# A change to a kernel

A Trainium2 kernel in Tile. Each change is traced through the code before it is run; then its result is given, and at the end why.

## The inputs

From the reference program:

~~~python
D_MODEL = 1024
BATCH = 1
SEQ = 1024
DEPTH = 1
D_PLE = 256
CONV_WIDTH = 4
NORM_EPS = 1e-6
RG_WIDTH = D_MODEL // 2
RG_BLOCKS = 8
RG_BLOCK = RG_WIDTH // RG_BLOCKS
RG_C = 8.0
GDN_HEADS = 8
GDN_DK = 128
GDN_DV = 128
GDN_KEY = GDN_HEADS * GDN_DK
GDN_VAL = GDN_HEADS * GDN_DV
GDN_CHUNK = 64
S5_WIDTH = D_MODEL // 2
S5_GROUP = 16
S5_GROUPS = S5_WIDTH // S5_GROUP
S5_STATE = 64
D_MIX = RG_WIDTH + GDN_VAL + S5_WIDTH
N_IN = 2 * RG_WIDTH + 2 * GDN_KEY + 2 * GDN_VAL + 2 * GDN_HEADS + 2 * S5_WIDTH
kernel_name = 'hymba_style_rglru_gdn_s5_hybrid'
_first_inputs = setup_inputs
_narrow_inputs = setup_inputs
~~~

The reference program's inputs, by name, type and shape:

~~~text
x: float32 [1, 1024, 1024]
p: float32 [1, 1, 1024, 256]
norm_g: float32 [1, 1024]
w_in: float32 [1, 1024, 6160]
rg_conv_w: float32 [1, 4, 512]
rg_conv_b: float32 [1, 512]
rg_w_a: float32 [1, 8, 64, 64]
rg_b_a: float32 [1, 512]
rg_w_x: float32 [1, 8, 64, 64]
rg_b_x: float32 [1, 512]
rg_lambda: float32 [1, 512]
gdn_conv_w: float32 [1, 4, 3072]
gdn_a_log: float32 [1, 8]
gdn_dt_bias: float32 [1, 8]
gdn_norm_g: float32 [1, 128]
s5_a_re: float32 [1, 32, 64]
s5_a_im: float32 [1, 32, 64]
s5_b_re: float32 [1, 32, 64, 16]
s5_b_im: float32 [1, 32, 64, 16]
s5_c_re: float32 [1, 32, 16, 64]
s5_c_im: float32 [1, 32, 16, 64]
s5_d: float32 [1, 512]
s5_log_dt: float32 [1, 32]
s5_w_glu: float32 [1, 512, 512]
s5_b_glu: float32 [1, 512]
w_out: float32 [1, 2048, 1024]
ple_norm_g: float32 [1, 1024]
ple_w_gate: float32 [1, 1024, 1024]
ple_w_proj: float32 [1, 256, 1024]
final_norm_g: float32 [1024]
~~~

## The kernel

This version passes the check below. Parts that the changes do not touch are left out, as marked.

~~~python
from contextlib import ExitStack
from inspect import isgenerator
import numpy as np
import concourse.bacc as bacc
import concourse.bass as bass
import concourse.tile as tile
from concourse import bass_utils, mybir
F32 = mybir.dt.float32
F32R = mybir.dt.float32r
AF = mybir.ActivationFunctionType
ALU = mybir.AluOpType
PSUM = bass.MemoryType.PSUM
DMA = "dma"
# ... lines 14 to 16 left out
P = 128
S = 1024
D = 1024
KB = D // P
NT = S // P
EPS = 1e-6
HEADS = 8
# ... lines 24 to 26 left out
SLOTS = dict(raw=2, cy=1, kT=4, dec=2, AT=3, qT=2, AQ=2, vn=2, sz=2, XT=2, kd=1, on=1, sA=1, sW=1)
class Task:
    def __init__(self, gen, lane, room, ready, prio, after):
        self.gen, self.lane, self.room, self.ready, self.prio, self.after, self.done = gen, lane, room, ready, prio, after, False
        self.name = gen.__name__
class Trunk:
# ... lines 33 to 35 left out
    def __init__(self, tc, ins, out, dbg=None):
        self.tc, self.nc, self.i, self.out = tc, tc.nc, ins, out
        self.dbg_aps = dbg or {}
        self.tasks, self.count, self.last = [], 0, {}
# ... lines 40 to 43 left out
        self.hleft, self.drains, self.cybusy, self.rawbusy = [4, 4], [], [], []
# ... lines 45 to 47 left out
    def pin(self, ins):
        prev = self.last.get(ins.engine)
# ... lines 50 to 52 left out
        self.last[ins.engine] = ins.name
# ... lines 54 to 82 left out
    def account(self):
        code = self.nc.cur_bb.bb.instructions
        last = 0.0
        for ins in code[self.seen:]:
# ... lines 87 to 96 left out
            for w, t, r in acc:
                m = self.mem.get(t.name)
                if m is None:
                    m = self.mem[t.name] = {}
                    if hasattr(t, "tag"):
# ... lines 102 to 105 left out
                        old.append(t.name)
# ... lines 107 to 137 left out
            last = max(last, end + (0.91 if unit == DMA else 0.25))
        self.seen = len(code)
        self.late = max(self.late, last)
        return last
# ... lines 142 to 155 left out
        return sum(p is pool for p, _ in self.open.values()) + n <= self.bufs[pool]
    def spawn(self, gen, lane, prio=1, after=(), room=None):
        t = Task(gen, lane, room, self.account(), prio, tuple(after))
        self.tasks.append(t)
        self.tasks.sort(key=lambda z: z.prio)
        return t
    def step(self, t):
# ... lines 163 to 166 left out
        t.after = ()
# ... lines 168 to 173 left out
        except StopIteration:
            t.done = True
# ... lines 176 to 178 left out
    def when(self, t):
        if not all(a.done for a in t.after):
# ... lines 181 to 205 left out
    def need(self, *tasks):
        self.wait(lambda: all(t.done for t in tasks))
    def slot(self, tag, shape, name, dtype=F32):
        return self.wk.tile(shape, dtype, name=name, tag=tag, bufs=SLOTS[tag])
# ... lines 210 to 231 left out
        I = mybir.dt.int32
# ... lines 233 to 258 left out
    def norm_x(self, hpool, sp, startup):
# ... lines 260 to 262 left out
        gb = self.slot("kd", [P, D], "gb")
        next(startup)
        xt, there = [], []
        for t, tag in enumerate(("dec", "dec", "AT", "AT", "raw", "raw", "qT", "qT")):
            xt.append(self.slot(tag, [P, D], "xt"))
            self.account()
            nc.sync.dma_start(out=xt[t], in_=self.i["x"][t * P:(t + 1) * P, :])
            there.append(self.account())
# ... lines 271 to 314 left out
    def take(self, key):
        self.need(self.wtask[key])
# ... lines 317 to 323 left out
    def psum(self):
        self.need(*self.drains[-2:-1])
        return self.psp.tile([P, 512], F32, name="pp")
    def project(self, blk, evac, room=None, then=None):
        whi, wlo = self.take(blk)
        for half in range(2):
# ... lines 330 to 337 left out
            self.drains.append(self.spawn(self.drain(ps, evac, half), "a", -1, self.drains[-1:], room))
            if then:
                then(half)
    def project_conv(self, blk, wconv, bias, act=None):
# ... lines 342 to 344 left out
        self.rawbusy.append(lambda: all(t.done for t in out))
# ... lines 346 to 365 left out
        self.project(blk, evac, lambda: all(t.done for t in busy),
                     lambda half: out.append(self.spawn(conv(half), "v", 1, self.drains[-1:])))
        self.cybusy = list(out)
        return y, raw, out
    def gates(self, pool, keep):
# ... lines 371 to 385 left out
        bT = self.slot("kT", [32, S], "baT")
# ... lines 387 to 475 left out
        self.grow = self.dram.tile([HEADS, S], F32, name="grow")
        nc.sync.dma_start(out=self.grow.rearrange("h (t i) -> (h t) i", t=NT), in_=gr)
        self.gc = gc
    def decay(self, h):
# ... lines 480 to 491 left out
        nc.sync.dma_start(out=self.dec[h], in_=gb.rearrange("p t i -> p (t i)"))
# ... lines 493 to 507 left out
    def rg_tile(self, i, after):
        xr, raw, cv = self.project_conv(i, self.rcw[:, i, :], self.rcb[:, i:i + 1])
        box = []
        t = self.spawn(self.rg_post(i, xr, raw, box), "pe", after=cv + after, room=self.psa)
        self.cybusy = [t]
        self.rawbusy[-1] = lambda: t.done
        return t, box
    def rg_gate(self, i, box):
        sg = self.slot("sz", [P, S], "rsg")
        self.project(4 + i, lambda ps, half, sl: self.nc.scalar.activation(out=sg[:, sl], in_=ps, func=AF.Silu))
        box.extend((self.drains[-1], sg))
    def rg_post(self, i, xr, raw, box):
        nc = self.nc
        r = self.slot("dec", [P, S], "rr")
        gi = self.slot("dec", [P, S], "rgi")
        H = [slice(0, 512), slice(512, 1024)]
        for w in range(2):
            ps = []
            for half in range(2):
                yield "pe", self.psa
                ps.append(self.ps(self.psa, [P, 512]))
# ... lines 529 to 555 left out
        yield "v", lambda: box and box[0].done
        sg = box[1]
# ... lines 558 to 592 left out
    def s5_base(self, keep, pool):
# ... lines 594 to 596 left out
        are = self.load(pool, "s5_a_re", sh)
# ... lines 598 to 653 left out
        pr, pi = wide[:, :, 0:9], wide[:, :, 9:18]
        v.memset(pr[:, :, 0:1], 1.0)
        v.memset(pi[:, :, 0:1], 0.0)
        v.tensor_tensor(out=pr[:, :, 1], in0=er, in1=cs, op=m)
        v.tensor_copy(out=pi[:, :, 1], in_=im)
        tp1, tp2 = wide[:, :, 18:22], wide[:, :, 22:26]
        for n in (1, 2, 4):
            bc = lambda a: a[:, :, n:n + 1].to_broadcast([P, 32, n])
            self.cmul(v, pr[:, :, n + 1:2 * n + 1], pi[:, :, n + 1:2 * n + 1], pr[:, :, 1:n + 1], pi[:, :, 1:n + 1],
                      bc(pr), bc(pi), tp1[:, :, :n], tp2[:, :, :n])
# ... lines 664 to 669 left out
        for j in range(8):
            l = 7 - j
            cpy(Aq[H0, :, j], pr[H0, :, l])
            cpy(Aq[H1, :, j], pi[H1, :, l])
            ng(Bq[H0, :, j], pi[H0, :, l])
            cpy(Bq[H1, :, j], pr[H1, :, l])
            if j % 2:
                yield
        cpy(Ag[H0], pr[H0])
        ng(Ag[H1], pi[H1])
        ng(Bg[H0], pi[H0])
        ng(Bg[H1], pr[H1])
# ... lines 682 to 696 left out
    def s5_tables(self, i, pool, tabs):
# ... lines 698 to 700 left out
        gs = slice(8 * i, 8 * i + 8)
        bre, bim, cre, cim = (self.load(pool, n, [P, 8, 16], self.i[n][:, gs, :]) for n in
# ... lines 703 to 708 left out
        G = self.slot("kT", [P, 8, 8, 16], "s_G")
        kr, ki = (a[:, gs].unsqueeze(2).to_broadcast(sh) for a in self.s5k)
        Aq, Bq, Ag, Bg = (a[:, gs, :] for a in self.s5p)
# ... lines 712 to 730 left out
        QT = self.slot("kT", [P, 8, P], "s_QT")
# ... lines 732 to 744 left out
        v.tensor_copy(out=C[:, :, 0], in_=c8[:, gs])
        v.tensor_copy(out=Sn[:, :, 0], in_=s8[:, gs])
# ... lines 747 to 755 left out
        for q in range(2):
            pool_ = (self.psc, self.pso)[q]
            yield "pe", lambda: part.done and part.ready <= self.now and self.room(pool_)
# ... lines 759 to 765 left out
        tabs.extend((QT, Kp, Gf, C, Sn, R8[:, gs]))
# ... lines 767 to 769 left out
    def s5_in(self, i, tables, tabs, box, outs):
# ... lines 771 to 774 left out
        t = self.spawn(self.s5_post(i, uP, tabs), "d", 0, tables + self.drains[-1:])
        outs.append(self.spawn(self.s5_out(i, uP, box), "d", 1, outs[-1:] + [t], lambda: len(box) > 0))
        return t
    def s5_gate(self, i):
# ... lines 779 to 786 left out
        sv = self.spawn(save(), "d", 1, self.drains[-1:])
        self.rawbusy.append(lambda: sv.done)
    def s5_post(self, i, uP, tabs):
# ... lines 790 to 796 left out
        U = self.slot("kd", sh, "s_U")
# ... lines 798 to 849 left out
        for q in range(2):
            yield "pe", lambda: shifted.done and self.room(self.psg)
# ... lines 852 to 862 left out
    def s5_out(self, i, uP, box):
        nc = self.nc
        f = lambda a: a.rearrange("p g k -> p (g k)")
        Yc = box[0].tile([P, 8, P], F32, name="s_Yc", bufs=1)
# ... lines 867 to 873 left out
    def gdn_setup(self, cp):
# ... lines 875 to 877 left out
        self.adiag = self.dram.tile([HEADS, 4, NT, 32, 32], F32, name="adiag")
        self.xdiag = self.dram.tile([HEADS, 4, NT, 32, 32], F32, name="xdiag")
        self.decs = 0
        self.hd = [dict() for _ in range(HEADS)]
    def load_dec(self, h):
        yield "d", lambda: self.decs < SLOTS["dec"]
        self.decs += 1
        dec = self.slot("dec", [P, NT, P], "dec")
        self.nc.sync.dma_start(out=dec, in_=self.dec[h].rearrange("p (t i) -> p t i", t=NT))
        return dec
    def k_proj(self, h):
        nc, d = self.nc, self.hd[h]
        kT = d["kT"] = self.slot("kT", [P, S], "kT")
        def act(y, raw, sl):
            nc.scalar.activation(out=kT[:, sl], in_=y[:, sl], func=AF.Silu)
            yield
        y, raw, cv = self.project_conv(16 + h, self.gcw[:, 8 + h, :], None, act)
        d["k"] = self.spawn(self.k_post(h, cv), "d", after=cv[:1] + [self.decays[h]] + ([self.hd[h - 3]["levels"]] if h >= 3 else []))
    def sums(self, src, cv):
        nc = self.nc
        ss = self.tiny.tile([P, NT], F32, name="ss", bufs=2)
        for q in range(2):
            yield "pe", lambda: cv[q].done and cv[q].ready <= self.now and self.room(self.psg)
# ... lines 901 to 914 left out
    def k_post(self, h, cv):
        nc, d = self.nc, self.hd[h]
        kT = d["kT"]
        hs = slice(h * NT, (h + 1) * NT)
        dec = yield from self.load_dec(h)
        ps = yield from self.sums(kT, cv)
# ... lines 921 to 928 left out
        AT = d["AT"] = self.slot("AT", [P, NT, P], "AT")
        for q in range(2):
            pt = yield from self.products(kT, kT, q)
            self.open[pt.name][1] = 4
            yield "v"
            for k in range(4):
                t = 4 * q + k
                nc.vector.scalar_tensor_tensor(out=AT[:, t, :], in0=pt[:, k, :], scalar=bp[:, t:t + 1],
                                               in1=dec[:, t, :], op0=ALU.mult, op1=ALU.mult)
                if k == 1:
                    yield
        self.decs -= 1
# ... lines 941 to 944 left out
    def solve(self, h0):
# ... lines 946 to 965 left out
    def q_proj(self, h):
        nc, d = self.nc, self.hd[h]
# ... lines 968 to 973 left out
    def q_post(self, h, cv):
        nc, d = self.nc, self.hd[h]
        dec = yield from self.load_dec(h)
# ... lines 977 to 979 left out
        AQ = d["AQ"] = self.slot("AQ", [P, NT, P], "AQ")
        for q in range(2):
            pt = yield from self.products(d["kT"], d["qT"], q)
            yield "v"
            nc.vector.tensor_tensor(out=AQ[:, 4 * q:4 * q + 4, :], in0=pt, in1=dec[:, 4 * q:4 * q + 4, :], op=ALU.mult)
        self.decs -= 1
    def v_proj(self, h):
        nc, d = self.nc, self.hd[h]
# ... lines 988 to 993 left out
    def v_post(self, h, y):
        nc, d = self.nc, self.hd[h]
# ... lines 996 to 1005 left out
    def z_proj(self, h):
        nc, d = self.nc, self.hd[h]
        sz = d["sz"] = self.slot("sz", [P, S], "sz")
        self.project(32 + h, lambda ps, half, sl: nc.scalar.activation(out=sz[:, sl], in_=ps, func=AF.Silu))
        d["z"] = self.drains[-1]
    def levels(self, h):
        nc, gp, d = self.nc, self.gp, self.hd[h]
        a = nc.scalar
        AT = d["AT"]
        XT = d["XT"] = self.slot("XT", [P, NT, P], "XT")
# ... lines 1016 to 1061 left out
    def chain(self, h):
        nc, gp, d = self.nc, self.gp, self.hd[h]
        v, a = nc.vector, nc.scalar
        kT, qT, AQ, XT, vn, bp = (d[k] for k in ("kT", "qT", "AQ", "XT", "vn", "bp"))
        on = d["on"] = self.slot("on" if h % 2 else "kd", [P, NT, P], "on")
        so = d["so"] = gp.tile([P, NT], F32, name="so", bufs=2)
        Sm = None
        for t in range(NT):
            hc = h * NT + t
            sl = slice(t * P, (t + 1) * P)
            R = vn[:, 0, :]
            if t:
                p1 = self.ps(self.psc, [P, P])
                self.mm(out=p1, lhsT=kT[:, sl], rhs=Sm, start=True, stop=True)
            po = self.ps(self.pso, [P, 2, P], 2 if t else 1)
            if t:
                self.mm(out=po[:, 1, :], lhsT=qT[:, sl], rhs=Sm, start=True, stop=True)
            if t < NT - 1:
                pk = self.ps(self.psa, [P, P])
                self.tr(out=pk, in_=kT[:, sl], identity=self.ident)
            if t:
                yield "v"
                R = gp.tile([P, P], F32, name="R", bufs=2)
                v.scalar_tensor_tensor(out=R, in0=p1, scalar=self.negc[:, hc:hc + 1], in1=vn[:, t, :],
                                       op0=ALU.mult, op1=ALU.add)
                oi = gp.tile([P, P], F32, name="oi", bufs=2)
                a.activation(out=oi, in_=po[:, 1, :], func=AF.Copy, scale=self.egc[:, hc:hc + 1])
            if t < NT - 1:
                kd = gp.tile([P, P], F32, name="kd", bufs=2)
                a.activation(out=kd, in_=pk, func=AF.Copy, scale=self.ekd[:, hc:hc + 1])
            yield "pe", self.psc
            p2 = self.ps(self.psc, [P, P])
            self.mm(out=p2, lhsT=XT[:, t, :], rhs=R, start=True, stop=True)
            yield "v"
            V = gp.tile([P, P], F32, name="V", bufs=2)
            v.tensor_scalar(out=V, in0=p2, scalar1=bp[:, t:t + 1], scalar2=None, op0=ALU.mult)
            yield "pe", self.psc
            if t < NT - 1:
                p3 = self.ps(self.psc, [P, P])
                self.mm(out=p3, lhsT=kd, rhs=V, start=True, stop=True)
            self.mm(out=po[:, 0, :], lhsT=AQ[:, t, :], rhs=V, start=True, stop=True)
            yield "v"
            if t < NT - 1:
                So, Sm = Sm, gp.tile([P, P], F32, name="Sm", bufs=2)
                if t == 0:
                    v.tensor_copy(out=Sm, in_=p3)
                else:
                    v.scalar_tensor_tensor(out=Sm, in0=So, scalar=self.egl[:, hc:hc + 1], in1=p3,
                                           op0=ALU.mult, op1=ALU.add)
            self.spawn(self.chain_out(h, t, po, oi if t else None), "v", 0)
            yield "pe", lambda: self.room(self.psc) and self.room(self.pso) and self.room(self.psa)
    def chain_out(self, h, t, po, oi):
        nc, gp, d = self.nc, self.gp, self.hd[h]
        on = d["on"]
        if t == 0:
            nc.vector.tensor_copy(out=on[:, 0, :], in_=po[:, 0, :])
        else:
            nc.vector.tensor_tensor(out=on[:, t, :], in0=oi, in1=po[:, 0, :], op=ALU.add)
        yield "a"
        sq = gp.tile([P, P], F32, name="osq", bufs=1)
        nc.scalar.activation(out=sq, in_=on[:, t, :], func=AF.Square, accum_out=d["so"][:, t:t + 1])
        d["out"] = t
    def finish(self, h):
        nc, gp, d = self.nc, self.gp, self.hd[h]
        v = nc.vector
        on, so, sz = d["on"], d["so"], d["sz"]
        r = gp.tile([P, NT], F32, name="orr", bufs=2)
        yield "v", lambda: d["out"] == NT - 1
        v.scalar_tensor_tensor(out=r, in0=so, scalar=1.0 / 128, in1=d["cq"], op0=ALU.mult, op1=ALU.add)
        r = self.rsqrt(gp, r, NT, "or")
        szv = sz.rearrange("p (t i) -> p t i", t=NT)
        for q in range(2):
            yield "v"
            ts = slice(4 * q, 4 * q + 4)
            v.tensor_tensor(out=on[:, ts, :], in0=on[:, ts, :], in1=r[:, ts].unsqueeze(2).to_broadcast([P, 4, P]),
                            op=ALU.mult)
            yield "pe", self.psa
            pt = self.ps(self.psa, [P, 4, P])
            self.transpose4(on.rearrange("p t i -> p (t i)"), q, pt)
            yield "v"
            v.scalar_tensor_tensor(out=szv[:, ts, :], in0=pt, scalar=self.gng[:, 0:1], in1=szv[:, ts, :],
# ... lines 1143 to 1149 stand in the diff
            prev = [hd[h - 1]["chain"]] if h else []
            d["chain"] = self.spawn(self.chain(h), "pe", 0, [d["levels"], d["q"], d["v"]] + prev,
                                    lambda: self.room(self.psc) and self.room(self.pso) and self.room(self.psa))
            d["fin"] = self.spawn(self.finish(h), "v", 1, [d["chain"], d["z"]])
            if h + 3 < HEADS:
                self.need(*prev)
                self.k_proj(h + 3)
                if h % 2 == 0:
                    hd[h + 2]["solve"] = hd[h + 3]["solve"] = self.spawn(self.solve(h + 2), "d", 2, [hd[h + 2]["k"], hd[h + 3]["k"]])
            if h + 1 < HEADS:
                n = hd[h + 1]
                n["levels"] = self.spawn(self.levels(h + 1), "g", 1, [n["solve"], d["levels"]] + prev)
                self.need(*prev)
# ... lines 1163 to 1169 stand in the diff
            for l, r in ((ah, bh), (ah, bl), (al, bh)):
                self.fill(out=ps, lhsT=l, rhs=r, start=(n == 0), stop=(n == last))
                n += 1
# ... lines 1173 to 1178 stand in the diff
            hi, lo = self.slot(ta, [P, S], "gzh", F32R), self.slot(tb, [P, S], "gzl", F32R)
# ... lines 1180 to 1187 stand in the diff
            z = self.slot("cy", [P, S], "gz")
            nc.sync.dma_start(out=z, in_=self.zd[i])
            g = self.slot("sz", [P, S], "gg")
            nc.sync.dma_start(out=g, in_=self.sgd[i])
            yield "g"
            nc.gpsimd.tensor_tensor(out=g, in0=g, in1=z, op=ALU.mult)
            box.append(g)
        def post(i, sig, box):
            nc.vector.tensor_tensor(out=sig, in0=sig, in1=box[0].rearrange("p (j c) -> p c j", c=P), op=ALU.mult)
            yield "d"
            nc.sync.dma_start(out=self.mix[12 + i], in_=sig.rearrange("p c j -> p (c j)"))
        t = []
        for i in range(4):
            wh, wl = self.take(("g", i))
# ... lines 1202 to 1208 stand in the diff
                self.mm3(ps, [((wh[:, k, :], wl[:, k, :]), (zs[k][0][:, sl], zs[k][1][:, sl])) for k in range(4)])
# ... lines 1210 to 1216 stand in the diff
        self.ppd = self.dram.tile([S, D], F32, name="ppd")
        H = [slice(0, 512), slice(512, 1024)]
        raws, hl = {}, {}
        tags = iter((("vn", "vn"), ("XT", "XT"), ("sz", "sz"), ("on", "sA")))
        src = ("pT", "ple_w_proj")
        for n in range(2):
            for k in range(2):
                raws[n, k] = self.slot("kT", [P, S], "praw")
                a, b = next(tags)
                hl[n, k] = self.slot(a, [P, S], "ph", F32R), self.slot(b, [P, S], "pl", F32R)
        def part(half, n, k):
            r, (hi, lo) = raws[n, k][:, H[half]], (z[:, H[half]] for z in hl[n, k])
            nc.scalar.copy(out=hi, in_=r)
            e, lane = (nc.gpsimd, "g") if half else (nc.vector, "v")
            yield lane
            e.tensor_tensor(out=lo, in0=r, in1=hi.bitcast(F32), op=ALU.subtract)
        parts = {}
        for half, n in ((0, 0), (0, 1), (1, 1), (1, 0)):
            for k in range(2):
                nc.sync.dma_start(out=raws[n, k][:, H[half]], in_=self.i[src[n]][k * P:(k + 1) * P, H[half]])
                parts[half, n, k] = self.spawn(part(half, n, k), "a", 0)
            if (half, n) != (0, 0):
                yield
        def save(ps, t, nh, o):
            nc.scalar.copy(out=o[:, H[nh]], in_=ps)
            if nh:
                yield "g"
                nc.gpsimd.dma_start(out=self.ppd[t * P:(t + 1) * P, :], in_=o)
            yield
        yield
        for t in range(NT):
            tl = slice(t * P, (t + 1) * P)
            o = self.slot("AQ", [P, D], "po")
            for nh in range(2):
                self.need(*(parts[z, n, k] for k in range(2) for z, n in ((t // 4, 0), (nh, 1))))
                ps = self.psum()
                self.mm3(ps, [((hl[0, k][0][:, tl], hl[0, k][1][:, tl]), (hl[1, k][0][:, H[nh]], hl[1, k][1][:, H[nh]]))
                              for k in range(2)])
                self.drains.append(self.spawn(save(ps, t, nh, o), "a", -1, self.drains[-1:]))
    def wstream(self):
        nc = self.nc
        items = [("o", nh, k) for nh in range(2) for k in self.korder] + [("g", n2, k) for n2 in range(2) for k in range(KB)]
        for n, key in enumerate(items):
            yield "d", lambda: self.wused + 16 > n and n < len(self.ws) + 2
            w = self.i["w_out" if key[0] == "o" else "ple_w_gate"]
            raw = self.slot("raw", [P, 512], "wsr")
            nc.sync.dma_start(out=raw, in_=w[key[2] * P:(key[2] + 1) * P, 512 * key[1]:512 * key[1] + 512])
            hl = self.fr.tile([P, 2, 512], F32R, name="ws", bufs=16)
            self.spawn(self.split_late(raw, hl, key, self.ws), "a", 1)
    def split_late(self, raw, hl, key, store):
        nc = self.nc
        nc.scalar.copy(out=hl[:, 0, :], in_=raw)
        yield "v"
        nc.vector.tensor_tensor(out=hl[:, 1, :], in0=raw, in1=hl[:, 0, :].bitcast(F32), op=ALU.subtract)
        store[key] = hl
    def mstream(self):
        nc = self.nc
        n = 0
        for nh in range(2):
            for g in range(2):
                for k in self.korder:
                    yield "d", lambda: self.mused + 3 > n and n < len(self.ms) + 2 and (k != 4 + HEADS - 1 or self.hd[HEADS - 1]["fin"].done)
                    raw = self.slot("dec", [P, 512], "mr")
                    nc.sync.dma_start(out=raw, in_=self.mix[k, :, 512 * g:512 * g + 512])
                    m = self.slot("AT", [P, 2, 512], "mhl", F32R)
                    self.spawn(self.split_late(raw, m, (nh, g, k), self.ms), "a", 1)
                    n += 1
    def until(self, store, key):
        self.wait(lambda: key in store)
        return store[key]
    def out_proj(self):
        nc = self.nc
        self.h = [self.slot(t, [P, D], "h") for t in ("qT", "qT", "AQ", "AQ", "vn", "vn", "XT", "XT")]
        sets = [[(self.psp, "pp")] * 2 + [(self.psg, "pg")] * 2,
                [(self.psa, "pg")] * 2 + [(self.psc, "pc"), (self.pso, "po")]]
        def add(tt, sl, ps, nh):
            xt = self.slot("cy", [P, 512], "fx")
            nc.sync.dma_start(out=xt, in_=self.i["x"][tt * P:(tt + 1) * P, sl])
            yield "v"
            nc.vector.tensor_tensor(out=self.h[tt][:, sl], in0=ps, in1=xt, op=ALU.add)
# ... lines 1297 to 1303 left out
        for nh in range(2):
            sl = slice(512 * nh, 512 * nh + 512)
            for g in range(2):
                if n >= 2:
                    self.need(*adds[4 * n - 8:4 * n - 4])
# ... lines 1309 to 1320 left out
                for t in range(4):
                    adds.append(self.spawn(add(4 * g + t, sl, ps[t], nh), "d", 0, adds[-1:]))
# ... lines 1323 to 1336 left out
    def ple_transpose(self, t):
        ta, tb = ("kT", "kT") if t % 2 else ("sA", "sW")
# ... lines 1339 to 1342 left out
    def stream_setup(self):
        self.ws, self.ms, self.wused, self.mused = {}, {}, 0, 0
        self.norms, self.hT, self.hs = {}, {}, {}
        self.korder = list(range(3 + HEADS)) + [12, 13, 14, 15, 3 + HEADS]
    def ple_gains(self):
        nc = self.nc
        self.plg = self.slot("kT", [P, D], "plg")
        nc.sync.dma_start(out=self.plg, in_=self.i["ple_norm_g"].partition_broadcast(P))
        self.fng = self.slot("kT", [P, D], "fng")
        nc.sync.dma_start(out=self.fng, in_=self.i["final_norm_g"].partition_broadcast(P))
    def ple(self, sp):
        nc = self.nc
        def fetch(t, box):
            pp = self.slot("dec", [P, D], "fpp")
            nc.sync.dma_start(out=pp, in_=self.ppd[t * P:(t + 1) * P, :])
            box.append(pp)
            yield
        def gated(t, gt, box, sl):
            e, lane = (nc.vector, "v") if t == NT - 1 else (nc.gpsimd, "g")
            yield lane
            e.tensor_tensor(out=gt[:, sl], in0=gt[:, sl], in1=box[0][0][:, sl], op=ALU.mult)
# ... lines 1364 to 1366 left out
            nc.scalar.activation(out=gt[:, sl], in_=self.h[t][:, sl], func=AF.Square,
                                 accum_out=box[1][:, sl.start // 512:sl.start // 512 + 1])
        def post(t, ss2):
            ht = self.h[t]
            r2 = sp.tile([P, 1], F32, name="fs2", bufs=2)
            nc.vector.tensor_tensor(out=r2, in0=ss2[:, 0:1], in1=ss2[:, 1:2], op=ALU.add)
            r2 = self.rstd_of(sp, r2, 1.0 / D, EPS, 1, "fr2")
            yield
            for sl in ([slice(0, D)] if t < NT - 1 else [slice(0, 512), slice(512, D)]):
                nc.vector.scalar_tensor_tensor(out=ht[:, sl], in0=ht[:, sl], scalar=r2[:, 0:1], in1=self.fng[:, sl],
                                               op0=ALU.mult, op1=ALU.mult)
                yield "d"
                nc.sync.dma_start(out=self.out[t * P:(t + 1) * P, sl], in_=ht[:, sl])
                yield "v"
        posts = []
        for t in range(NT):
            box = []
            f = self.spawn(fetch(t, box), "d", 1, posts[-2:-1])
            self.until(self.hT, t)
            if t + 2 < NT:
                self.spawn_norm(t + 2)
            th, tlo = self.hT[t]
            if t >= 2:
                self.need(posts[t - 2])
            gt = self.slot("on" if t % 2 else "kd", [P, D], "fgt")
            ss2, parts = sp.tile([P, 2], F32, name="fss2", bufs=2), []
            for n2 in range(2):
                sl = slice(512 * n2, 512 * n2 + 512)
                wg = [self.until(self.ws, ("g", n2, k)) for k in range(KB)]
                ps = self.psum()
                self.mm3(ps, [((th[:, k, :], tlo[:, k, :]), (wg[k][:, 0, :], wg[k][:, 1, :])) for k in range(KB)])
                self.drains.append(self.spawn(self.drain(ps, lambda ps, half, sl, gt=gt: nc.scalar.activation(
                    out=gt[:, sl], in_=ps, func=AF.Sigmoid), n2), "a", -1, self.drains[-1:]))
                parts.append(self.spawn(gated(t, gt, (box, ss2), sl), "d", 0, [f] + self.drains[-1:]))
            posts.append(self.spawn(post(t, ss2), "v", 0, parts))
            if t + 2 < NT:
                self.spawn_transpose(t + 2)
        self.need(*posts)
    def build(self):
        tc, nc = self.tc, self.nc
        with ExitStack() as st:
            E = st.enter_context
            self.stack = st
            self.dram = E(tc.tile_pool(name="dram", bufs=1, space=DRAM))
            self.mix = self.dram.tile([16, P, S], F32, name="mix")
            cp = E(tc.tile_pool(name="const", bufs=1))
            self.tiny = cp
            self.wk = E(tc.tile_pool(name="wk", bufs=1))
            self.consts(cp)
            self.psp = E(tc.tile_pool(name="psp", bufs=2, space=PSUM))
            self.psg = E(tc.tile_pool(name="psg", bufs=2, space=PSUM))
            self.psa = E(tc.tile_pool(name="psa", bufs=2, space=PSUM))
            self.psc = E(tc.tile_pool(name="psc", bufs=1, space=PSUM))
            self.pso = E(tc.tile_pool(name="pso", bufs=1, space=PSUM))
            hst = ExitStack()
            self.wp = E(tc.tile_pool(name="wp", bufs=2, side="right"))
            hp = hst.enter_context(tc.tile_pool(name="hn", bufs=1, side="right"))
            self.names = {self.psp: "pp", self.psg: "pg", self.psa: "pg", self.psc: "pc", self.pso: "po"}
            self.bufs = {self.psp: 2, self.psg: 2, self.psa: 2, self.psc: 1, self.pso: 1}
            order = [dict(x=0, e=4, s=40, g=44)[z] + i for z, i in ORDER] + [16, 17, 18, 8, 24, 32]
            for h in range(HEADS - 1):
                order += ([19 + h] if h + 3 < HEADS else []) + [9 + h, 25 + h, 33 + h]
            order += [("g", i) for i in range(4)]
            self.follow = dict(zip(order, order[1:]))
            self.ud = self.dram.tile([4, P, 8, P], F32, name="ud")
            self.yd = self.dram.tile([4, P, 8, P], F32, name="yd")
            self.zd = self.dram.tile([4, P, S], F32, name="zd")
            self.sgd = self.dram.tile([4, P, S], F32, name="sgd")
            self.dec = self.dram.tile([HEADS, P, S], F32, name="dec")
            with ExitStack() as s5s:
                s5k = s5s.enter_context(tc.tile_pool(name="s5k", bufs=1))
                p1 = s5s.enter_context(tc.tile_pool(name="p1s", bufs=1))
                sbs = ExitStack()
                sb = sbs.enter_context(tc.tile_pool(name="s0", bufs=1))
                base = self.spawn(self.s5_base(s5k, sb), "d", BASE)
                self.step(base)
                startup = self.ple_proj()
                self.norm_x(hp, cp, startup)
                self.fetch(order[0])
                g = self.spawn(self.gates(sb, cp), "d", GATES)
                self.s5d = self.load(s5k, "s5_d", [P, 4])
                tabs, tiles, outs, box, self.shifted = [[] for _ in range(4)], [], [], [], set()
                tables = [self.spawn(self.s5_tables(0, p1, tabs[0]), "d", TAB, [base])]
                for _ in startup:
                    pass
                self.need(base)
                self.rg_setup(cp)
                rg, dec = [g], []
                self.decays = dec
                for kind, i in ORDER:
                    if kind == "s":
                        self.need(*outs[:-1])
                        if i < 3:
                            tables.append(self.spawn(self.s5_tables(i + 1, p1, tabs[i + 1]), "d", 2, tables[-1:] + tiles[-1:]))
                        tiles.append(self.s5_in(i, [tables[i]] + tiles[-1:], tabs[i], box, outs))
# ... lines 1462 to 1471 stand in the diff
                            sbs.close()
                            box.append(s5s.enter_context(tc.tile_pool(name="s5y", bufs=1)))
                self.gdn_setup(cp)
                for h in range(HEADS):
# ... lines 1476 to 1496 stand in the diff
                self.need(prep)
                self.glu(zs, bg)
                self.out_proj()
                self.ple(cp)
def layout(x, norm_g, w_in, rg_lambda, gdn_a_log, gdn_dt_bias, **kw):
    a = {k: np.asarray(v) for k, v in kw.items()}
    o = {}
    o["x"] = np.asarray(x)[0]
    o["norm_g"] = np.asarray(norm_g)[0]
    w = np.asarray(w_in)[0]
    big = np.concatenate([w[:, :5120], w[:, 5136:]], axis=1)
    o["w_blk"] = big.reshape(KB, P, 48, P).transpose(2, 1, 0, 3)
    o["w_ba"] = w[:, 5120:5136].reshape(KB, P, 16).transpose(1, 0, 2)
    o["rg_lambda"] = np.asarray(rg_lambda)[0].reshape(4, P).T
    o["gdn_a_log"] = np.asarray(gdn_a_log)[0]
    o["gdn_dt_bias"] = np.asarray(gdn_dt_bias)[0]
    o["rg_conv_w"] = a["rg_conv_w"][0].reshape(4, 4, P).transpose(2, 1, 0)
    for n in ("rg_conv_b", "rg_b_a", "rg_b_x", "s5_d"):
        o[n] = a[n][0].reshape(4, P).T
    for n in ("rg_w_a", "rg_w_x"):
        o[n] = a[n][0].reshape(4, 2, 64, 64)
    dup = lambda z: np.concatenate([z, z], axis=0)
    o["s5_log_dt"] = a["s5_log_dt"][0]
    for n in ("s5_a_re", "s5_a_im"):
        o[n] = dup(a[n][0].T)
    for n in ("s5_b_re", "s5_b_im"):
        o[n] = dup(a[n][0].transpose(1, 0, 2))
    for n in ("s5_c_re", "s5_c_im"):
        o[n] = dup(a[n][0].transpose(2, 0, 1))
    o["gdn_conv_w"] = a["gdn_conv_w"][0].reshape(4, 24, P).transpose(2, 1, 0)
    o["gdn_norm_g"] = a["gdn_norm_g"][0].reshape(P, 1)
    o["s5_w_glu"] = a["s5_w_glu"][0].reshape(4, P, 4, P).transpose(2, 1, 0, 3)
    o["s5_b_glu"] = a["s5_b_glu"][0].reshape(4, P).T
    o["pT"] = a["p"][0, 0].T
    for n in ("w_out", "ple_norm_g", "ple_w_gate", "ple_w_proj"):
        o[n] = a[n][0]
    o["final_norm_g"] = a["final_norm_g"]
    return {k: np.ascontiguousarray(v) for k, v in o.items()}
_NC = None
def program(shapes):
    nc = bacc.Bacc("TRN2", target_bir_lowering=False, num_devices=1)
    ins = {n: nc.dram_tensor("in_" + n, s, F32, kind="ExternalInput").ap() for n, s in shapes.items()}
    out = nc.dram_tensor("out_y", (S, D), F32, kind="ExternalOutput").ap()
    with tile.TileContext(nc) as tc:
        Trunk(tc, ins, out).build()
    nc.compile()
    return nc
def kernel(**inputs):
    a = layout(**inputs)
    nc = program({k: v.shape for k, v in a.items()})
    r = bass_utils.run_bass_kernel_spmd(nc, [{"in_" + k: v for k, v in a.items()}], core_ids=[0])
    return r.results[0]["out_y"].reshape(1, S, D)
~~~

## The check

Each version is built for the chip and then run in the instruction-level simulator with its race detector on. The run must end, and the outputs must be finite and agree with the reference within bounds. A version can fail by a data race, a semaphore race, a deadlock, NaN or inf, wrong values, a read of memory that it has not written, or a refusal by the build. The simulator fills memory that was never written with NaN and refuses most reads of bytes that still belong to an earlier tile. Tile gives a tile its slot at its first write; tiles of one tag take their slots in the order in which the code first writes them, while other ready work may be reordered; a deadlock over slots is found when the kernel is built.

## Change 1, to the kernel above

~~~diff
--- before.py
+++ after.py
@@ -1143,7 +1143,7 @@
                                    op0=ALU.mult, op1=ALU.mult)
         yield "d"
         nc.sync.dma_start(out=self.mix[4 + h], in_=sz)
-    def gdn(self):
+    def gdn(self, zs):
         hd = self.hd
         for h in range(HEADS):
             d = hd[h]
@@ -1163,7 +1163,10 @@
                 self.q_proj(h + 1)
                 self.v_proj(h + 1)
                 self.need(*([hd[h - 1]["fin"]] if h else self.decays))
+                if h == HEADS - 2:
+                    prep = self.spawn(self.glu_prep(zs), "d", 0)
                 self.z_proj(h + 1)
+        return prep
     def mm3(self, ps, pairs):
         n, last = 0, 3 * len(pairs) - 1
         for (ah, al), (bh, bl) in pairs:
@@ -1173,6 +1176,8 @@
     def glu_prep(self, zs):
         nc = self.nc
         for k, (ta, tb) in enumerate((("kT", "kT"), ("sA", "sW"), ("vn", "XT"), ("qT", "AQ"))):
+            yield "d", lambda: self.decs < SLOTS["dec"] and (self.hd[7]["solve"], self.hd[6]["chain"])[k > 1].done
+            self.decs += 1
             z = self.slot("dec", [P, S], "gz")
             nc.sync.dma_start(out=z, in_=self.zd[k])
             yield "a"
@@ -1180,8 +1185,8 @@
             nc.scalar.copy(out=hi, in_=z)
             yield "v"
             nc.vector.tensor_tensor(out=lo, in0=z, in1=hi.bitcast(F32), op=ALU.subtract)
+            self.decs -= 1
             zs.append((hi, lo))
-            yield "d"
     def glu(self, zs, bg):
         nc = self.nc
         def pre(i, box):
@@ -1202,7 +1207,7 @@
             self.need(*t[-2:-1])
             sig = self.slot("kT" if i % 2 else "kd", [P, P, 8], "gs")
             box = []
-            pr = self.spawn(pre(i, box), "d", 1, t[-1:])
+            pr = self.spawn(pre(i, box), "d", 0, t[-1:])
             for half in range(2):
                 sl = slice(512 * half, 512 * half + 512)
                 ps = self.psum()
@@ -1210,7 +1215,7 @@
                 self.drains.append(self.spawn(self.drain(ps, lambda ps, half, sl, i=i, sig=sig: nc.scalar.activation(
                     out=sig[:, :, 4 * half:4 * half + 4].rearrange("p c j -> p j c"),
                     in_=ps.rearrange("p (j c) -> p j c", c=P), func=AF.Sigmoid, bias=bg[:, i:i + 1]), half), "a", -1, self.drains[-1:]))
-            t.append(self.spawn(post(i, sig, box), "v", 1, self.drains[-1:] + [pr]))
+            t.append(self.spawn(post(i, sig, box), "v", 0, self.drains[-1:] + [pr]))
         return t
     def ple_proj(self):
         nc = self.nc
@@ -1462,10 +1467,11 @@
                     elif kind == "g":
                         self.s5_gate(i)
                     elif kind == "x":
-                        self.need(*rg[1:])
+                        last = rg[1:]
                         t, gate = self.rg_tile(i, rg)
                         rg = [g, t]
                     else:
+                        self.need(*last)
                         self.rg_gate(i, gate)
                         if i == 0:
                             self.need(g, base)
@@ -1476,21 +1482,20 @@
                     dec.append(self.spawn(self.decay(h), "d", 1 if h < 3 else 2, dec[-2:-1] + rg if h < 3 else dec[-2:]))
                 self.k_proj(0)
                 self.k_proj(1)
+                self.k_proj(2)
                 self.need(*tiles, *outs)
             with tc.tile_pool(name="gdn", bufs=1) as self.gp:
                 hd = self.hd
                 bg = self.load(cp, "s5_b_glu", [P, 4])
                 hd[0]["solve"] = hd[1]["solve"] = self.spawn(self.solve(0), "d", 2, [hd[0]["k"], hd[1]["k"]])
-                self.k_proj(2)
                 hd[0]["levels"] = self.spawn(self.levels(0), "g", 1, [hd[0]["solve"]])
                 self.q_proj(0)
                 self.v_proj(0)
                 self.z_proj(0)
-                self.gdn()
+                zs = []
+                prep = self.gdn(zs)
                 hst.close()
                 self.fr = st.enter_context(tc.tile_pool(name="fr", bufs=1, side="right"))
-                zs = []
-                prep = self.spawn(self.glu_prep(zs), "d", 0)
                 self.stream_setup()
                 self.spawn(self.wstream(), "d", 1, [prep])
                 self.spawn(self.mstream(), "d", 1, [prep])
~~~

### Trace

1. The diff, in order.
   - `gdn` takes `zs`, spawns `glu_prep(zs)` at h = 6, and returns `prep`.
   - `glu_prep` gains a wait before each k on `self.decs` and on `hd[7]["solve"]` or `hd[6]["chain"]`. It counts its "dec" tile in `decs` and drops the trailing `yield "d"`. Tags: dec, kT, sA, sW, vn, XT, qT, AQ.
   - `glu`: `pre` and `post` go from priority 1 to 0.
   - Build loop: the wait on the previous `rg_post` moves from the "x" branch to the "e" branch, through the name `last`. Tags: raw, cy, dec, sz.
   - `k_proj(2)` moves before `need(*tiles, *outs)` and the gdn pool. Tags: kT, AT, dec, raw, cy.
   - `zs` is created before `gdn`, and the later spawn goes.

2. Names. `prep` is bound at h = 6, inside `if h + 1 < HEADS`, so the return at h = 7 finds it. `hd[7]["solve"]` is set at h = 4 (h + 3 = 7, h even). `hd[6]["chain"]` is set at the head of the h = 6 trip. The lambda reads `k` while the generator stands at that k. `self.decs` comes from `gdn_setup`. `last` is bound at an "x" before its "e", since `gate` is bound there too. All close.

3. Does the "dec" count stay right? `load_dec` waits for `self.decs < SLOTS["dec"]`, which is 2, and adds one. `glu_prep` waits on the same bound, adds one, writes z by DMA, reads it in the ACT copy and the DVE subtract, then subtracts one. It waits on no head while holding the count. The maximum is 2 tiles in 2 slots. `mstream`, which takes "dec" without the counter, is spawned after `prep`. `k_post(7)` precedes `solve(6)`, which serves both heads, and `q_post(7)` can only share the count. This closes.

4. Does k = 0 steal a live kT slot? There are four slots, and at h = 6 the last holders are heads 4, 5, 6 and 7. `self.need(*([hd[h - 1]["fin"]] ...))` with h = 6 needs `fin` of head 5, which comes after chain 5, which follows chain 4. The readers of kT for 4 and 5 are therefore already issued. `hd[7]["solve"].done` follows `hd[7]["k"]`, so head 7's kT has been written first. hi and lo take the slots of heads 4 and 5, while 6 and 7 keep theirs. Closed by the `need` and the solve gate.

5. k = 1 takes sA and sW, one slot each. The printed earlier user is `ple_proj`'s "on"/"sA" pair. The body of `solve` is left out, but solve(6) is the last solve, and the gate waits for it. Whether `levels` also takes these tags is in left-out lines.

6. k = 2 and 3 take vn, XT, qT and AQ, two slots each. The gate is `hd[6]["chain"].done`, and chain reads all four of head 6's tiles. Head 7 needs one slot of each and `prep` one of each. If the `prep` tile is first written before head 7's, it gets head 5's or 6's slot, and head 7 gets the other; if after, it gets head 6's. Two holders fit two slots in both orders, so no cycle arises. `zs` receives four pairs, in order k = 0..3, before `self.need(prep)` ends.

7. Does `glu` meet a held slot now that it may start earlier? sig for i = 0 takes "kd", last held by head 6's `on`. `finish(6)` reads it, and no `need` names that task before `glu`. Were the Sigmoid drain written ahead of `chain_out(6)`'s Square on ACT, the queue would block. ScalarE is strict FIFO in the Trainium skill's PSUM page. Against that, k = 2 and k = 3 of `prep` each start after chain 6. Each passes through a DMA load, an ACT copy and a DVE subtract; the DMA page gives about 2 µs fixed per transfer. Then 12 matmuls precede the first drain, and `chain_out` has priority 0. `finish(6)` has several µs to be issued. The scheduling lines are left out; the margin looks ample but is not enforced.

8. sig for i = 1 takes kT of head 6, whose chain is issued. For i = 3, `self.need(*t[-2:-1])` has finished t[1], so sig of i = 1 is free even while head 7 holds its own. The priority changes alter only order; `post` still follows `pr` and the drain. Closed.

9. Removed wait before "x". For x of tile i + 1, `project_conv` reaches its evacuations with `lambda: all(t.done for t in busy)`, and `rg_tile` has set `cybusy = [t]`. If `busy` is that list, as the printed lambda suggests, the single cy slot is not rewritten before the previous `rg_post` ends. `rg_post` is spawned with `after=cv + after`, where `after` is `[g, t]`, so its two "dec" tiles follow the earlier pair. Could the earlier `rg_post` lack its gate? It waits on `box[0].done`, filled by its "e". The passing code waited for that task at the next "x", so "e" came earlier in ORDER. Its gate drain also stands before the new drains in the chain. `rawbusy[-1]` covers raw. In the "e" branch, `need(*last)` precedes the new sz tile. No cycle shows.

10. `k_proj(2)` earlier. The weight order `[16, 17, 18, 8, 24, 32]` has block 18 next, which agrees. Does `k_post(2)` touch `self.gp` before it exists? Its printed head uses only `nc` and `d`; `sums` uses `self.tiny`; posts 0 and 1 could already run there. AT has three slots for heads 0, 1 and 2.

11. kT under that move: k0, k1 and k2 hold three, leaving one for `s_G` and `s_QT` of S5 tile 3. QT3 alone fits. If `s5_tables(3)` had not yet written its tiles, G and QT with three k tiles would make five, and k0 is freed only by chain 0 after `need(*tiles, *outs)`. That task is spawned at "s" of i = 2, after tables[2] and tiles[1]. The "s" of i = 3 needs `outs[:-1]`, so outs[1] and with it tiles[1] are done. Two k projections, each of two psum halves, and the first half of the third follow before k2's activation is first written. The tables are very likely issued by then. ORDER, the lane code and the AT users in S5 are left out, so this remains a possible, unproven deadlock.

12. Weighing. Tile orders the data accesses, including reads of `self.zd`, so races have no opening. The remaining risk is a slot cycle: kT with k2 (step 11) first, then kd (step 7). Neither follows from printed lines. The riskiest new access is `glu_prep`'s write into head tags during heads 6 and 7, closed by `(self.hd[7]["solve"], self.hd[6]["chain"])[k > 1].done` and the `need` on head 5's `fin`. The forecast is a pass, with deadlock as the main alternative.

Verdict before the run: it passes the check (chance of passing: 70 in 100).

### Result

The version deadlocked.

~~~text
DeadlockException: Deadlock detected!
Tile gg_8290 (needed by I-8291, InstDMACopy from kernel.py::1196) is waiting for a slot of tag 'sz' of pool 'wk' (bufs=2); all of that tag's slots are held by sz_7482, sz_8097.
If the tiles on a line above must be live at the same time, raise bufs= for their tag or give some of them another tag.
  line 1551, in kernel: nc = program({k: v.shape for k, v in a.items()})
  line 1545, in program: with tile.TileContext(nc) as tc:
~~~

## Trying a fix

The message says that `gg_8290`, first written by a DMA, finds both "sz" slots held by `sz_7482` and `sz_8097`; by age these are likely heads 6 and 7. The change spawns `glu_prep` inside `gdn` and lets it end once chain 6 is done, so `self.need(prep)` releases `glu`. `pre(0)`, now priority 0, puts its `gg` load on the sync queue. `finish(6)` still has to rewrite its `sz` and store it through the same queue, behind that load: a cycle. One repair is to have `finish(6)` issued first. Step 7 saw the same missing wait, but only for "kd", which `sig` takes from head 6's `on`. One wait before `glu` covers both; a wait in `pre` would leave "kd" open. The single "cy" tile has the same slip against head 7's "v" task, so that is awaited too.

~~~diff
--- before.py
+++ after.py
@@ -1500,5 +1500,5 @@
                 self.spawn(self.wstream(), "d", 1, [prep])
                 self.spawn(self.mstream(), "d", 1, [prep])
-                self.need(prep)
+                self.need(prep, hd[HEADS - 2]["fin"], hd[HEADS - 1]["v"])
                 self.glu(zs, bg)
                 self.out_proj()
~~~

After the wait head 6's "sz" and `on` have all their uses issued, so `gg` and `sig` find slots. Later `gg` tiles follow the previous `post` and can reuse that slot while head 7 keeps its own. Neither awaited task depends on `glu`, so the wait itself should end. What remains is `mstream`, started earlier beside head 7, with "AT" and uncounted "dec" tiles, and the early kT use of step 11, which the build seems to have got past. Chance of passing: 77 in 100.

The patched version passed the check.

The run confirms that the wait cures the deadlock; the patched version was not run on a chip. The wait stands before the whole of `glu`, so the first gate matmuls, too, are issued only after `finish(6)` and head 7's "v" task. The "cy" part guesses at left-out lines of `v_post`: no message shows that slip, and no run tested that wait alone. The change itself stays. Another place is `after` of `pre(0)`, with a separate guard for `sig`.

## Why change 1 failed

The deciding rule is that a new tile of a tag whose slots are all held waits until a holder of one of them is released, so where the order of a queue is fixed, as in this kernel, a release that stands later on the same queue never comes unless another holder of the tag is released first. The check's text says that a deadlock over slots is found at the build; the queue order is read from the code.

Before the change no explicit wait protected these lines either. `glu_prep` was spawned only after `gdn` had returned, and `pre` had priority 1, like `finish`; since that version passed, this order evidently kept the `gg` load late enough, though the scheduling lines that would show it are left out.

On a chip. The build stops while the instructions are being ordered, so no program exists and nothing reaches a chip.

The trace in hindsight. Step 8 went wrong: "The priority changes alter only order". In this kernel written order decides who gets a slot, so order was the thing to test. No step counted the "sz" tag for `gg`, though step 1 had listed the priority change of `pre`. The count takes two lines: `self.slot("sz", [P, S], "gg")` against `SLOTS` with sz=2, and heads 6 and 7 as holders.

Step 7 did see that nothing makes `glu` wait for `finish(6)`, but applied this only to "kd", and weighed it by time: a margin that "looks ample but is not enforced", ranked second in step 12. A margin in microseconds is no wait, and `finish` has priority 1 against 0 for `pre`. The patched version guards the "kd" hazard with the same wait.

Step 9 traced the new sz tile of `rg_gate` but not that of `pre`. The kT cycle of step 11, ranked first in step 12, is not what the message reports. Step 12 named only the kT and "kd" cycles as the remaining risk, so its list lacked the "sz" cycle that the build met, and its forecast of a pass was wrong. The patched version leaves the early `k_proj(2)` as it is, and it passed.

To carry over. When a change lets a task start earlier or raises its priority, list every tag it writes and, for each, name what makes the last use of the slot it will take be issued without waiting on the new tile: the order of the code or an explicit wait. A margin of time is neither, least of all where that use may follow on the same queue.
